# A change to a kernel

A Trainium2 kernel in raw Bass. Each change is traced through the code before it is run; then its result is given, and at the end why.

## The inputs

From the reference program:

~~~python
D_MODEL = 2048
BATCH = 1
SEQ = 256
DEPTH = 1
PLE_DIM = 256
EPS = 1e-6
CONV_CH = D_MODEL // 4
CONV_WIDTH = 31
GLA_HEADS = 4
GLA_DV = D_MODEL // 16
GLA_DK = GLA_DV // 2
GLA_GATE_RANK = 16
GLA_TAU = 16.0
GLA_CHUNK = 64
MOBA_HEADS = 8
MOBA_HD = D_MODEL // 16
MOBA_BLOCK = 256
MOBA_TOPK = 3
MOBA_Q_CHUNK = 64
N_BRANCH = 3
FFN_DIM = ((8 * D_MODEL // 3 + 255) // 256) * 256
FFN_CONV_WIDTH = 3
IN_SIZES = (2 * CONV_CH,
            GLA_HEADS * GLA_DK,
            GLA_HEADS * GLA_DK,
            GLA_HEADS * GLA_DV,
            GLA_HEADS * GLA_DV,
            GLA_GATE_RANK,
            MOBA_HEADS * MOBA_HD,
            MOBA_HEADS * MOBA_HD,
            MOBA_HEADS * MOBA_HD)
IN_COLS = sum(IN_SIZES)
kernel_name = "hybrid_conformer_gla_moba_block"
_drawn_inputs = setup_inputs
def setup_inputs(seed: int = 0) -> dict:
    key = jax.random.key(seed)
    ks = jax.random.split(key, 32)
    L, D, F = DEPTH, D_MODEL, FFN_DIM
    def w(k, shape, fan_in):
        return jax.random.normal(k, shape, jnp.float32) * (fan_in ** -0.5)
    def gain(k, shape):
        return 1.0 + 0.05 * jax.random.normal(k, shape, jnp.float32)
    def bias(k, shape):
        return 0.01 * jax.random.normal(k, shape, jnp.float32)
    return {
        "x": jax.random.normal(ks[0], (BATCH, SEQ, D), jnp.float32),
        "p": jax.random.normal(ks[1], (DEPTH, BATCH, SEQ, PLE_DIM), jnp.float32),
        "norm_mix_g": gain(ks[2], (L, D)),
        "w_in": w(ks[3], (L, D, IN_COLS), D),
        "conv_w": w(ks[4], (L, CONV_WIDTH, CONV_CH), CONV_WIDTH),
        "conv_b": bias(ks[5], (L, CONV_CH)),
        "conv_ln_g": gain(ks[6], (L, CONV_CH)),
        "conv_ln_b": bias(ks[7], (L, CONV_CH)),
        "w_conv_out": w(ks[8], (L, CONV_CH, D), CONV_CH),
        "gla_w_a2": w(ks[9], (L, GLA_GATE_RANK, GLA_HEADS * GLA_DK), GLA_GATE_RANK),
        "gla_b_a": bias(ks[10], (L, GLA_HEADS * GLA_DK)),
        "gla_norm_g": gain(ks[11], (L, GLA_DV)),
        "w_gla_out": w(ks[12], (L, GLA_HEADS * GLA_DV, D), GLA_HEADS * GLA_DV),
        "moba_q_norm_g": gain(ks[13], (L, MOBA_HD)),
        "moba_k_norm_g": gain(ks[14], (L, MOBA_HD)),
        "w_moba_out": w(ks[15], (L, MOBA_HEADS * MOBA_HD, D), MOBA_HEADS * MOBA_HD),
        "w_gate": w(ks[16], (L, D, N_BRANCH * D), D),
        "b_gate": bias(ks[17], (L, N_BRANCH * D)),
        "w_out": w(ks[18], (L, D, D), D),
        "norm_ffn_g": gain(ks[19], (L, D)),
        "w_up": w(ks[20], (L, D, 2 * F), D),
        "ffn_conv_w": w(ks[21], (L, FFN_CONV_WIDTH, 2 * F), FFN_CONV_WIDTH),
        "w_down": w(ks[22], (L, F, D), F),
        "norm_ple_g": gain(ks[23], (L, D)),
        "w_ple_gate": w(ks[24], (L, D, D), D),
        "w_ple": w(ks[25], (L, PLE_DIM, D), PLE_DIM),
    }
def setup_inputs(seed=0):
    import zlib
    import numpy as np
    out = dict(_drawn_inputs(seed))
    spreads = {}
    factors = {'conv_b': 8.0,
     'conv_ln_g': 3.001,
     'conv_ln_b': 27.555,
     'gla_b_a': 22.222,
     'gla_norm_g': 3.374,
     'moba_q_norm_g': 8.0,
     'moba_k_norm_g': 8.0,
     'b_gate': 8.0,
     'norm_ple_g': 26.56}
    for name, (base, spread) in spreads.items():
        noise = np.random.default_rng([zlib.crc32(name.encode()), seed]).standard_normal(out[name].shape)
        drawn = base * np.exp(spread * noise) if base else spread * noise
        out[name] = __import__('jax').numpy.asarray(drawn.astype(out[name].dtype))
    for name, factor in factors.items():
        out[name] = (out[name] * factor).astype(out[name].dtype)
    return out
~~~

## The kernel

This version passes the check below. Parts that the changes do not touch are left out, as marked.

~~~python
from contextlib import ExitStack
import numpy as np
import concourse.bass as bass
from concourse import mybir
F32 = mybir.dt.float32
F32R = mybir.dt.float32r
ALU = mybir.AluOpType
ACT = mybir.ActivationFunctionType
AX_X = mybir.AxisListType.X
P = 128
D = 2048
S = 256
TT = S // P
KD = D // P
EPS = 1e-6
CONV_CH = D // 4
TAPS = 31
GLA_HEADS, GLA_DK, GLA_DV, GLA_RANK, GLA_TAU, GLA_CHUNK = 4, 64, 128, 16, 16.0, 64
HEADS, HD = 8, 128
PLE = 256
FFN = 5632
FT = FFN // P
FFN_TAPS = 3
RING = 4
W = 512
CH = 1024
QD = 4
C_VAL, C_GATE, C_QK, C_GV, C_GR, C_GA, C_MQ, C_MK, C_MV = 0, 512, 1024, 1536, 2048, 2560, 2576, 3600, 4624
GROUPS = []
# ... lines 30 to 52 left out
FIRST = {(name, g): c0 for name, g, c0, _ in GROUPS}
LAST = {(name, g): c0 + k - 1 for name, g, c0, k in GROUPS}
NUMBER = {(name, g): n for n, (name, g, _, _) in enumerate(GROUPS)}
N_STRAIGHT = len(GROUPS)
U_H, U_A, U_B, U_C, U_P, U_M, U_X1, U_F, U_X2 = 0, 4, 5, 6, 14, 15, 19, 23, 34
R_MIX, R_CB, R_LG, R_LB, R_GLA, R_Q, R_K, R_BG, R_FFN, R_PLE, R_ALL = 0, 16, 20, 24, 28, 29, 30, 31, 79, 95, 111
MASKED = -1e30
def trunk(nc, x, p, norm_mix_g, w_in, conv_w, conv_b, conv_ln_g, conv_ln_b, w_conv_out,
# ... lines 61 to 67 left out
        return nc.alloc_sbuf_tensor_at(name, shape, dtype, offset=offset)
    def new(name, shape, dtype=F32):
        n = 4 * int(np.prod(shape[1:]))
        t = at(name, shape, dtype, top[0])
        top[0] += (n + 31) // 32 * 32
        return t
# ... lines 74 to 78 left out
    xT = new("xT", [P, KD, S])
    full = new("full", [P, 2, QD, S])
    ms = new("ms", [P, 8])
    par = new("par", [P, R_ALL])
    parh = new("parh", [P, R_ALL])
    cw = new("cw", [P, TAPS * QD])
    fw = new("fw", [P, FFN_TAPS, 2 * FT])
    ident = new("ident", [P, P])
# ... lines 87 to 92 stand in the diff
    assert arena + 90 * KB <= nc.sbuf_usable_end, (arena, nc.sbuf_usable_end)
# ... lines 94 to 101 stand in the diff
    a_hi = ar("a_hi", [P, QD, S], 16, F32R)
    a_lo = ar("a_lo", [P, QD, S], 20, F32R)
    sqm = ar("sqm", [P, QD, S], 24)
    masks = ar("masks", [P, 7, P], 28)
    merged = ar("merged", [P, KD, S], 0)
    yb = ar("yb", [P, KD, S], 16)
    mq = ar("mq", [P, HEADS, S], 32)
    mk = ar("mk", [P, HEADS, S], 40)
# ... lines 110 to 117 left out
    wa2 = ar("wa2", [GLA_RANK, S], 73)
    brow = ar("brow", [1, S], 74)
# ... lines 120 to 126 left out
    sc = ar("sc", [P, 2, 3 * P], 72)
    pT = ar("pT", [P, 2, 3 * P], 78)
    m_hi = ar("m_hi", [P, KD, S], 32, F32R)
# ... lines 130 to 136 stand in the diff
    upv = ar("upv", [P, QD, 2 + S], 4.25)
    cg = ar("cg", [P, QD, S], 8.5)
    cv = ar("cv", [P, QD, S], 12.5)
# ... lines 140 to 142 left out
    ple = ar("ple", [P, TT, D], 68.5)
# ... lines 144 to 146 left out
    acc = [nc.alloc_psum_tensor(f"acc{i}", [P, QD, S], F32) for i in range(2)]
    fa = nc.alloc_psum_tensor("fa", [P, 2, 512], F32)
    fb = nc.alloc_psum_tensor("fb", [P, 2, 512], F32)
    def flat(t):
        return t[:].rearrange("p a b -> p (a b)")
    def sem(name):
        return nc.alloc_semaphore(name)
    chunk_landed = [sem(f"chunk_landed{i}") for i in range(RING)]
# ... lines 155 to 165 stand in the diff
    act_step, dve_step, pool_step = sem("act_step"), sem("dve_step"), sem("pool_step")
    la_sums, la_abs, la_exp, la_ready = sem("la_sums"), sem("la_abs"), sem("la_exp"), sem("la_ready")
    bc_sums, bc_ready = sem("bc_sums"), sem("bc_ready")
    conv_ready, mean_sums, xc_ready, xcsq_ready, var_sums, yh_ready, ytanh_ready = (
        sem(n) for n in ("conv_ready", "mean_sums", "xc_ready", "xcsq_ready", "var_sums", "yh_ready", "ytanh_ready"))
    norm_sums, qk_normed = sem("norm_sums"), sem("qk_normed")
    exps_wanted, exps_ready, level_ready, level_sums, att_ready = (
        sem(n) for n in ("exps_wanted", "exps_ready", "level_ready", "level_sums", "att_ready"))
    gla_o, gla_osq, gla_oss, gla_r = sem("gla_o"), sem("gla_osq"), sem("gla_oss"), sem("gla_r")
    sc_sums, sc_ready, sc_exp, pr_ready, pr_turned, pT_ready, pv_sums = (
        sem(n) for n in ("sc_sums", "sc_ready", "sc_exp", "pr_ready", "pr_turned", "pT_ready", "pv_sums"))
# ... lines 177 to 201 left out
    NG_UP1 = N_STRAIGHT
    NG_DOWN1 = NG_UP1 + 2 * PAIRS1
    NG_UP2 = NG_DOWN1 + 4
# ... lines 205 to 214 stand in the diff
    def _(sp):
        def chunk(c, src, k, i=None, step=0):
            if i is not None:
                sp.wait_ge(chunk_split, i * step + (c - RING + 1))
            elif c >= RING:
# ... lines 220 to 233 stand in the diff
                if name in cols:
                    chunk(c, wi[j * 256:(j + 1) * 256, cols[name]:cols[name] + W], 2)
                elif name == "alow":
                    chunk(c, wi[j * 1024:(j + 1) * 1024, C_GA:C_GA + P], 8)
                elif name == "mv":
                    chunk(c, wi[j * 256:(j + 1) * 256, C_MV + g * W:C_MV + (g + 1) * W], 2)
                elif name in ("gA", "gB", "gC"):
# ... lines 241 to 276 left out
    def _(pool):
        nc.gpsimd.memset(ones[:], 1.0).then_inc(pool_step, 1)
        nc.gpsimd.memset(small[:, 15:16], -0.5).then_inc(pool_step, 1)
        pool.wait_ge(pool_step, 2)
        nc.gpsimd.affine_select(out=ident[:], in_=ones[:], compare_op=ALU.is_equal, fill=0.0, base=0,
                                pattern=[[-1, P]], channel_multiplier=1).then_inc(consts, 1)
        def rsqrt(n, cols):
            pool.wait_ge(ms_ready, n)
            nc.gpsimd.tensor_tensor(ms[:, 0:cols], ms[:, 0:cols], small[:, 15:16].to_broadcast([P, cols]),
                                    ALU.pow).then_inc(rs_ready, 1)
        n = 2
# ... lines 288 to 298 stand in the diff
        blocks = tri[:].rearrange("p (b n) -> p b n", n=GLA_CHUNK)
        nc.gpsimd.affine_select(out=blocks, in_=blocks, compare_op=ALU.is_ge, fill=0.0, base=0,
                                pattern=[[-GLA_CHUNK, P // GLA_CHUNK], [0, GLA_CHUNK]],
# ... lines 302 to 330 left out
    def _(pe):
# ... lines 332 to 335 left out
        def feature_chunk(c, s, a_h, a_l, kt, first, last, i=None, step=0):
            pe.wait_ge(chunk_split, c + 1 if i is None else i * step + (c + 1))
            for k in range(2):
                for j in range(QD):
                    w = slice(k * W + j * P, k * W + (j + 1) * P)
                    mm = products(acc[s][:, j, :], w_hi[:, c % RING, w], w_lo[:, c % RING, w],
# ... lines 342 to 344 left out
        def token_chunk(c, s, a_h, a_l, kt, first, last, i=None, step=0):
            pe.wait_ge(chunk_split, c + 1 if i is None else i * step + (c + 1))
            dst = flat(acc[s])
            for k in range(2):
                for t in range(TT):
# ... lines 350 to 354 left out
                    mm = nc.tensor.matmul(o, sl, w_hi[:, c % RING, w], start=False, stop=last and k == 1, skip_group_check=True)
            mm.then_inc(chunk_used, 1)
        def column_sums(dst, src, n, k):
            for j in range(k):
                mm = nc.tensor.matmul(dst, ones[:], src[:, j, :n], start=j == 0, stop=j == k - 1, skip_group_check=True)
            return mm
        def token_sums(dst, src):
            for j in range(QD):
                for t in range(TT):
                    mm = nc.tensor.matmul(dst[:, 2 * j + t:2 * j + t + 1], src[:, j, t * P:(t + 1) * P], ones[:, 0:1],
                                          start=True, stop=True, skip_group_check=True)
            return mm
        def token_total(dst, src):
            for t in range(TT):
                for j in range(QD):
                    mm = nc.tensor.matmul(dst[:, t:t + 1], src[:, j, t * P:(t + 1) * P], ones[:, 0:1],
                                          start=j == 0, stop=j == QD - 1, skip_group_check=True)
            return mm
        def spread(n, dst, k):
            pe.wait_ge(rs_ready, n)
            for j in range(k):
                for t in range(TT):
                    i_ = 2 * j + t
                    mm = nc.tensor.matmul(dst[:, i_ * P:(i_ + 1) * P], ms[:, i_:i_ + 1].broadcast_to([P, P]), ident[:],
                                          start=True, stop=True, skip_group_check=True)
            mm.then_inc(rs_spread, 1)
# ... lines 381 to 394 stand in the diff
                for t in range(TT):
                    k = 4 * q + j
                    mm = nc.tensor.transpose(dst[:, j, t * P:(t + 1) * P], xtok[:, t, k * P:(k + 1) * P], ident[:])
            mm.then_inc(xq_turned, 1)
        spread(1, flat(acc[1]), 1)
        levels = {66: 0}
        levels.update({71 + 4 * n: n for n in range(1, 9)})
        def gla_level(n):
# ... lines 403 to 409 left out
            for par_ in range(2):
                r = slice(64 * par_, 64 * par_ + 64)
                for hp in range(2):
                    if n < 8:
                        for t in range(TT):
                            w = slice(hp * S + t * P, hp * S + (t + 1) * P)
                            mm = nc.tensor.matmul(fb[:, par_, (2 * hp + t) * P:(2 * hp + t + 1) * P], k[r, w], q[r, w],
                                                  start=True, stop=True, skip_group_check=True)
                    else:
                        mm = nc.tensor.matmul(fb[:, par_, hp * P:(hp + 1) * P], k[r, hp * S:hp * S + P],
                                              q[r, hp * S + P:hp * S + S], start=True, stop=True, skip_group_check=True)
            mm.then_inc(level_sums, 1)
        def scores(h):
            if h == 0:
                pe.wait_ge(qk_normed, 4)
                pe.wait_ge(unit_full, U_B + 1)
# ... lines 426 to 440 stand in the diff
            if h == 0:
                for n in (0, 1):
                    wait_taken(pe, NUMBER["mv", n])
            else:
                pe.wait_ge(unit_full, U_C + h)
            nc.tensor.matmul(fb[:, 1, 0:S], mv[:, 0, h * HD:(h + 1) * HD], pT[:, h % 2, 0:S], start=True, stop=False, skip_group_check=True)
            nc.tensor.matmul(fb[:, 1, P:S], mv[:, 1, h * HD:(h + 1) * HD], pT[:, h % 2, S:S + P], start=False, stop=True,
                             skip_group_check=True).then_inc(pv_sums, 1)
        gb0 = FIRST["gB", 0]
        for c in range(UP1):
            name, g, j, n, number = GROUP_AT[c]
# ... lines 452 to 458 stand in the diff
                    wait_taken(pe, number - 2)
            first, last = j == 0, j == n - 1
            if name in ("val", "gate", "qk", "gr", "mq", "mk", "mq2", "mk2", "gA", "gB", "gC"):
# ... lines 462 to 464 left out
            elif name in ("gv", "mv"):
                token_chunk(c, s, h_hi, h_lo, 2 * j, first, last)
            elif name == "alow":
                pe.wait_ge(chunk_split, c + 1)
                for k in range(8):
                    w = slice(k * P, (k + 1) * P)
                    mm = products(acc[s][:, 0, :], w_hi[:, c % RING, w], w_lo[:, c % RING, w], h_hi[:, 8 * j + k, :],
# ... lines 472 to 479 left out
            elif name == "yC":
                pe.wait_ge(unit_split, U_C + 2 * j + 2)
                feature_chunk(c, s, c_hi, c_lo, 2 * j, first, last)
            elif name == "wout":
                pe.wait_ge(unit_split, U_M + j // 2 + 1)
# ... lines 485 to 493 stand in the diff
                mm.then_inc(la_sums, 1)
            if c == 36:
                pe.wait_ge(la_ready, 1)
                pe.wait_ge(consts, 2)
                for hp in range(2):
                    for t in range(TT):
                        mm = nc.tensor.matmul(fb[:, 0, hp * S + t * P:hp * S + (t + 1) * P],
                                              ex[:, t * S + hp * P:t * S + (hp + 1) * P], tri[:], start=True, stop=True, skip_group_check=True)
                mm.then_inc(bc_sums, 1)
            if c == 52:
                pe.wait_ge(conv_ready, 1)
                pe.wait_ge(bc_ready, 1)
                column_sums(fb[:, 0, 0:S], val, S, QD).then_inc(mean_sums, 1)
            if c == 58:
                pe.wait_ge(xcsq_ready, 1)
                token_total(fb[:, 1, :], tanhg).then_inc(var_sums, 1)
            if c == 60:
                spread(3, fb[:, 1, :], 1)
            for k, name_ in enumerate(("mq", "mk", "mq2", "mk2")):
                if c == LAST[name_, 0] + 6:
                    wait_taken(pe, NUMBER[name_, 0])
# ... lines 515 to 522 stand in the diff
                pe.wait_ge(att_ready, 1)
                pe.wait_ge(qk_normed, 4)
                for h in range(GLA_HEADS):
                    a = 2 * (h % 2) + h // 2
                    o = slice((h % 2) * S, (h % 2) * S + S)
                    nc.tensor.matmul(fa[:, h // 2, o], gv[:, 0, h * P:(h + 1) * P], att[:, a, 0:2, :].rearrange("p a b -> p (a b)"),
                                     start=h % 2 == 0, stop=False, skip_group_check=True)
                    mm = nc.tensor.matmul(fa[:, h // 2, o.start + P:o.stop], gv[:, 1, h * P:(h + 1) * P], att[:, a, 2, :],
                                          start=False, stop=True, skip_group_check=True)
                mm.then_inc(gla_o, 1)
            if c == 113:
                pe.wait_ge(gla_osq, 1)
# ... lines 535 to 548 stand in the diff
                for k in range(2):
                    for t in range(TT):
                        mm = nc.tensor.transpose(fa[:, 0, k * S + t * P:k * S + (t + 1) * P], ptok[:, t, k * P:(k + 1) * P], ident[:])
                mm.then_inc(p_turned, 1)
        pe.wait_ge(xsum_ready, 4)
        pe.wait_ge(unit_full, U_P + 1)
        token_total(fa_flat, sqsum).then_inc(xss, 1)
# ... lines 556 to 577 left out
        for g in range(4):
            number = NG_PLEG + g
            wait_taken(pe, number - 2)
            for j in range(8):
# ... lines 582 to 585 left out
                if g == 1 and j < 4:
                    if j == 1:
                        pe.wait_ge(ms_ready, 9)
                    if j >= 2:
                        pe.wait_ge(x2_taken, j - 1)
                    dst = fb if j % 2 == 0 else fa
                    for t in range(TT):
                        for k in range(QD):
                            mm = nc.tensor.transpose(dst[:, t, k * P:(k + 1) * P], xT[:, 4 * j + k, t * P:(t + 1) * P], ident[:])
                    mm.then_inc(x2_turned, 1)
            if g == 0:
                pe.wait_ge(xsum_ready, 8)
                token_total(fa_flat, sqsum).then_inc(xss, 1)
# ... lines 599 to 612 stand in the diff
        def high(c, i=None, step=0):
            highs[0] = c + 1 if i is None else i * step + (c + 1)
            if i is None:
                act.wait_ge(chunk_landed[c % RING], 16 * (c // RING + 1))
                if c >= RING:
                    act.wait_ge(chunk_used, c - RING + 1)
            else:
                act.wait_ge(chunk_landed[c % RING], i * (16 * step // RING) + 16 * (c // RING + 1))
                act.wait_ge(chunk_used, i * step + (c - RING + 1))
            A.copy(w_hi[:, c % RING, :], raw[:, c % RING, :]).then_inc(chunk_high, 1)
        def unit_to_high(u, src, dst, need=None):
            act.wait_ge(unit_full, u + 1 if need is None else need)
            A.copy(dst, src).then_inc(unit_high, 1)
# ... lines 626 to 640 stand in the diff
        def take(number, dst, src, scale=None):
            if scale is None:
                return A.copy(dst, src).then_inc(taken[number % 2], 1)
            return A.mul(dst, src, scale).then_inc(taken[number % 2], 1)
        gb0 = FIRST["gB", 0]
        for c in range(4, UP1 + 12):
            high(c)
            e = c - RING
            if e in GROUP_AT and e == LAST[GROUP_AT[e][:2]]:
# ... lines 650 to 655 left out
                elif name == "gate":
                    A.activation(tanhg[:], a[:], ACT.Tanh, scale=0.5).then_inc(taken[number % 2], 1)
# ... lines 658 to 662 left out
                elif name == "gv":
                    take(number, flat(gv), flat(a))
                elif name == "gr":
                    A.activation(tmpg[:], flat(a), ACT.Tanh, scale=0.5)
                    take(number, gr[:], a[:], 0.5)
# ... lines 668 to 674 stand in the diff
                elif name == "mv":
                    take(number, mv[:, :, g * W:(g + 1) * W], flat(a).rearrange("p (t n) -> p t n", t=TT))
                elif name == "yA":
                    take(number, merged[:, 4 * g:4 * g + 4, :], a[:], 0.5)
                elif name in ("yB", "yC"):
# ... lines 680 to 684 left out
                elif name in ("gA", "gB", "gC"):
# ... lines 686 to 690 left out
                    for j in range(QD):
                        col = R_BG + 16 * b + 4 * g + j
                        last = A.activation(gt[:, j, :], a[:, j, :], ACT.Tanh, bias=parh[:, col:col + 1], scale=0.5)
                    last.then_inc(taken[number % 2], 1)
                elif name == "ple":
                    take(number, ple[:, :, g * W:(g + 1) * W], flat(a).rearrange("p (t n) -> p t n", t=TT), 0.5)
            if c == 33:
# ... lines 698 to 704 stand in the diff
                act.wait_ge(bc_sums, 1)
                A.copy(bc[:], fb[:, 0, :]).then_inc(bc_ready, 1)
            if c == 57:
                earlier()
                act.wait_ge(xc_ready, 1)
                A.activation(tanhg[:], val[:], ACT.Square).then_inc(xcsq_ready, 1)
            if c == 66:
                earlier()
                act.wait_ge(yh_ready, 1)
                A.activation(tanhg[:], val[:], ACT.Tanh).then_inc(ytanh_ready, 1)
# ... lines 715 to 717 left out
            for n in range(1, 9):
                if c == 72 + 4 * n:
                    earlier()
                    act.wait_ge(exps_wanted, n)
                    A.activation(ex[:], ex[:], ACT.Exp).then_inc(exps_ready, 1)
            if c == 112:
                earlier()
                act.wait_ge(gla_o, 1)
                A.activation(tmpg[:], fa[:].rearrange("p b n -> p (b n)"), ACT.Square).then_inc(gla_osq, 1)
            if c == 120:
# ... lines 728 to 751 stand in the diff
            for g in range(4):
                if c == LAST["gC", g] + 5:
                    earlier()
                    unit(U_M + g)
                if c == LAST["wout", g] + 5:
# ... lines 757 to 761 left out
                    A.activation(sqx[:], xT[:, 4 * g:4 * g + 4, :], ACT.Square).then_inc(xsq_ready, 1)
# ... lines 763 to 805 left out
        for c in range(PLEG + 12, END + 4):
# ... lines 807 to 813 left out
            for g in range(4):
                if c == PLEG + 8 * g + (13 if g == 0 else 11):
# ... lines 816 to 820 left out
                    for t in range(TT):
                        last = A.activation(gt2[:, t, :], flat(acc[number % 2])[:, t * W:(t + 1) * W], ACT.Tanh,
                                            scale=small[:, 14 - t:15 - t])
                    last.then_inc(taken[number % 2], 1)
    @block.vector
    def _(dve):
        V = nc.vector
        steps = [0]
        def step(ins):
            ins.then_inc(dve_step, 1)
            steps[0] += 1
        def sync():
            dve.wait_ge(dve_step, steps[0])
        splits = [0]
        def earlier():
            dve.wait_ge(chunk_split, splits[0])
        def split(c, i=None, step=0):
            splits[0] = c + 1 if i is None else i * step + (c + 1)
            dve.wait_ge(chunk_high, c + 1 if i is None else i * step + (c + 1))
            V.tensor_tensor(w_lo[:, c % RING, :], raw[:, c % RING, :], w_hi[:, c % RING, :].bitcast(F32),
                            ALU.subtract).then_inc(chunk_split, 1)
        def unit(u):
            hi, lo, n = unit_dst(u)
            dve.wait_ge(unit_high, u + 1)
# ... lines 845 to 865 stand in the diff
                    dve.wait_ge(unit_split, q - 1)
                for j in range(QD):
                    k = 4 * q + j
                    last = V.scalar_tensor_tensor(full[:, q % 2, j, :], xT[:, k, :], par[:, R_MIX + k:R_MIX + k + 1],
                                                  rB[:], ALU.mult, ALU.mult)
# ... lines 871 to 879 left out
        def conv_tap(k):
            sync()
            for j in range(QD):
                src = apad[:, j, k:k + S]
# ... lines 884 to 886 left out
                else:
                    last = V.scalar_tensor_tensor(val[:, j, :], src, w, val[:, j, :], ALU.mult, ALU.add)
# ... lines 889 to 892 left out
        def level_exponents(n):
# ... lines 894 to 896 left out
            if n < 8:
# ... lines 898 to 901 left out
                if half < GLA_CHUNK:
                    last = V.tensor_tensor(e[:, :, 1, :], b[:, :, 1, :], end, ALU.subtract)
# ... lines 904 to 920 left out
        def level_add(n):
# ... lines 922 to 926 left out
            src = fb[:].rearrange("p b (h t n) -> p (b h) t n", h=2, t=TT)
            dst = att[:, :, 0:3:2, :]
# ... lines 929 to 933 left out
            if n == 1:
                dve.wait_ge(consts, 2)
            step(V.tensor_tensor(t, src, mask, ALU.mult))
            sync()
            step(V.tensor_tensor(dst, dst, t, ALU.add))
        gb0 = FIRST["gB", 0]
        norm_at = {}
        for k, name_ in enumerate(("mq", "mk", "mq2", "mk2")):
            norm_at[LAST[name_, 0] + 10] = (k, "ms")
# ... lines 943 to 949 stand in the diff
                earlier()
                conv_tap(c - 21)
            if c == 32:
                earlier()
                dve.wait_ge(la_sums, 1)
                z = fb[:, :, 0:S]
# ... lines 956 to 969 left out
            if c == 56:
                earlier()
                dve.wait_ge(mean_sums, 1)
                V.scalar_tensor_tensor(val[:], quad(fb[:, 0, 0:S]), -1.0 / CONV_CH, val[:], ALU.mult, ALU.add).then_inc(xc_ready, 1)
            if c in norm_at:
                k, what = norm_at[c]
                earlier()
# ... lines 977 to 995 stand in the diff
                for j in range(QD):
                    last = V.tensor_scalar(val[:, j, :], val[:, j, :], parh[:, R_LG + j:R_LG + j + 1],
                                           parh[:, R_LB + j:R_LB + j + 1], ALU.mult, ALU.add)
                last.then_inc(yh_ready, 1)
            if c == 68:
                earlier()
                dve.wait_ge(ytanh_ready, 1)
                V.scalar_tensor_tensor(full[:, U_A % 2, :, :], tanhg[:], 1.0, val[:], ALU.add, ALU.mult).then_inc(unit_full, 1)
# ... lines 1004 to 1019 left out
            if c == 113:
# ... lines 1021 to 1023 left out
                V.scalar_tensor_tensor(gr[:].rearrange("p j s -> p (j s)"), fa[:].rearrange("p b n -> p (b n)"),
                                       par[:, R_GLA:R_GLA + 1], gr[:].rearrange("p j s -> p (j s)"),
                                       ALU.mult, ALU.mult).then_inc(gla_r, 1)
            if c == 117:
                earlier()
                dve.wait_ge(gla_oss, 1)
# ... lines 1030 to 1045 stand in the diff
                    b = 2 + 6 * (h % 2)
                    dve.wait_ge(sc_sums, h + 1)
                    if h == 0:
# ... lines 1049 to 1072 stand in the diff
                    q = slice(4 * g, 4 * g + 4)
                    if c == LAST[name, g] + (6 if b < 2 else 5):
                        earlier()
                        wait_taken(dve, NUMBER[name, g])
                        if b == 0:
                            wait_taken(dve, NUMBER["yA", g])
                            V.scalar_tensor_tensor(merged[:, q, :], gt[:], 1.0, merged[:, q, :], ALU.add, ALU.mult).then_inc(gate_merged, 1)
# ... lines 1080 to 1097 left out
            for g in range(4):
# ... lines 1099 to 1116 left out
                if c == LAST["wout", g] + 6:
# ... lines 1118 to 1123 left out
                    V.tensor_tensor(sqsum[:], sqsum[:], sqx[:], ALU.add).then_inc(xsum_ready, 1)
            if c == UP1 + 2:
                earlier()
                dve.wait_ge(xss, 1)
# ... lines 1128 to 1134 stand in the diff
                sync()
        d0 = steps[0]
        def up(c0, pairs, group0, pair0, u0, d0):
            with dve.Fori(0, pairs) as i:
                def conv(src, dst, col, taps, done):
                    dve.wait_ge(tap_ready, i * 2 + taps)
                    for j in range(QD):
                        last = V.scalar_tensor_tensor(dst[:, j, :], src[:, j, 1:1 + S], fw[:, 1, bass.ds(i * QD + (col + j), 1)],
                                                      dst[:, j, :], ALU.mult, ALU.add)
                    last.then_inc(dve_step, 1)
                def conv2(src, dst, col, count, done):
                    dve.wait_ge(dve_step, i * 2 + count)
                    for j in range(QD):
                        last = V.scalar_tensor_tensor(dst[:, j, :], src[:, j, 0:S], fw[:, 0, bass.ds(i * QD + (col + j), 1)],
# ... lines 1149 to 1267 left out
~~~

## The check

Each version is built for the chip and then run in the instruction-level simulator with its race detector on. The run must end, and the outputs must be finite and agree with the reference within bounds. A version can fail by a data race, a semaphore race, a deadlock, NaN or inf, wrong values, a read of memory that it has not written, or a refusal by the build. The simulator fills memory that was never written with NaN and refuses most reads of bytes that still belong to an earlier tile.

## Change 1, to the kernel above

~~~diff
--- before.py
+++ after.py
@@ -87,6 +87,7 @@
     ones = new("ones", [P, P])
     tri = new("tri", [P, P])
     cmask = new("cmask", [P, 3, P])
+    rq = new("rq", [P, 2, 8])
     rB = new("rB", [P, S])
     small = new("small", [P, 16])
     arena = top[0]
@@ -94,8 +95,8 @@
     def ar(name, shape, kb, dtype=F32):
         return at(name, shape, dtype, arena + int(kb * KB))
     xtok = ar("xtok", [P, TT, D], 0)
-    junk = ar("junk", [P, D], 16)
-    pst = ar("pst", [P, 5, P], 32)
+    junk = ar("junk", [P, 4 * TT, W], 48)
+    pst = ar("pst", [P, 6, P], 32)
     val = ar("val", [P, QD, S], 0)
     tanhg = ar("tanhg", [P, QD, S], 4)
     apad = ar("apad", [P, QD, TAPS - 1 + S], 8)
@@ -130,7 +131,7 @@
     m_lo = ar("m_lo", [P, KD, S], 48, F32R)
     p_hi = ar("p_hi", [P, 2, S], 64, F32R)
     p_lo = ar("p_lo", [P, 2, S], 66, F32R)
-    ptok = ar("ptok", [P, TT, PLE], 70)
+    ptok = ar("ptok", [P, TT, PLE], 82)
     sqx = ar("sqx", [P, QD, S], 0)
     sqsum = ar("sqsum", [P, QD, S], 4)
     upg = ar("upg", [P, QD, 2 + S], 0)
@@ -155,11 +156,13 @@
     chunk_high, chunk_split, chunk_used = sem("chunk_high"), sem("chunk_split"), sem("chunk_used")
     taken = [sem("taken0"), sem("taken1")]
     unit_full, unit_high, unit_split = sem("unit_full"), sem("unit_high"), sem("unit_split")
-    x_landed, par_landed, p_landed = sem("x_landed"), sem("par_landed"), sem("p_landed")
+    x_landed = [sem(f"x_landed{q}") for q in range(4)]
+    gain_landed, par_landed, p_landed = sem("gain_landed"), sem("par_landed"), sem("p_landed")
     out_landed = [sem("out_landed0"), sem("out_landed1")]
     consts = sem("consts")
     ms_ready, rs_ready = sem("ms_ready"), sem("rs_ready")
-    par_sums, par_ready = sem("par_sums"), sem("par_ready")
+    gain_turned, gain_ready, par_turned, par_ready = (
+        sem(n) for n in ("gain_turned", "gain_ready", "par_turned", "par_ready"))
     ssq_ready = sem("ssq_ready")
     xq_turned, xq_taken = sem("xq_turned"), sem("xq_taken")
     rs_spread, rb_ready = sem("rs_spread"), sem("rb_ready")
@@ -205,10 +208,10 @@
     NG_DOWN2 = NG_UP2 + 2 * PAIRS2
     NG_PLEG = NG_DOWN2 + 4
     assert NG_UP1 % 2 == 0
-    rows = [(norm_mix_g[0], R_MIX), (conv_b[0], R_CB), (conv_ln_g[0], R_LG), (conv_ln_b[0], R_LB),
+    rows = [(conv_b[0], R_CB), (conv_ln_g[0], R_LG), (conv_ln_b[0], R_LB),
             (gla_norm_g[0], R_GLA), (moba_q_norm_g[0], R_Q), (moba_k_norm_g[0], R_K), (b_gate[0], R_BG),
             (norm_ffn_g[0], R_FFN), (norm_ple_g[0], R_PLE)]
-    PAR_DMAS = len(rows) + 1 + FFN_TAPS + 2
+    par_dmas = len(rows) + 1 + FFN_TAPS + 2
     block = nc.Block()
     block.__enter__()
     @block.sync
@@ -220,14 +223,15 @@
                 sp.wait_ge(chunk_split, c - RING + 1)
             sp.dma_start(raw[:, c % RING, :].rearrange("p (k n) -> p k n", k=k),
                          src.rearrange("(k p) n -> p k n", p=P)).then_inc(chunk_landed[c % RING], 16)
-        for t in range(TT):
-            sp.dma_start(xtok[:, t, :], x[0, t * P:(t + 1) * P, :]).then_inc(x_landed, 16)
+        for q in range(4):
+            sp.dma_start(xtok[:, :, q * W:(q + 1) * W],
+                         x[0, :, q * W:(q + 1) * W].rearrange("(t p) n -> p t n", p=P)).then_inc(x_landed[q], 16)
         wi, wg = w_in[0], w_gate[0]
         cols = {"val": C_VAL, "gate": C_GATE, "qk": C_QK, "gv": C_GV, "gr": C_GR, "mq": C_MQ,
                 "mk": C_MK, "mq2": C_MQ + W, "mk2": C_MK + W}
         for name, g, c0, n in GROUPS:
-            if name == "gC" and g == 0:
-                sp.wait_ge(chunk_used, FIRST["gC", 0])
+            if name == "gB" and g == 1:
+                sp.wait_ge(chunk_used, FIRST["gB", 0])
                 sp.dma_start(ptok[:], p[0, 0].rearrange("(t p) n -> p t n", p=P)).then_inc(p_landed, 16)
             for j in range(n):
                 c = c0 + j
@@ -288,11 +292,18 @@
         nc.gpsimd.memset(cmask[:], 0.0).then_inc(pool_step, 1)
         n += 1
         pool.wait_ge(pool_step, n)
-        for b in (1, 2):
+        for b in (0, 2):
             nc.gpsimd.affine_select(out=cmask[:, b, :], in_=cmask[:, b, :], compare_op=ALU.is_ge, fill=MASKED,
                                     base=0, pattern=[[-1, P]], channel_multiplier=1).then_inc(pool_step, 1)
             n += 1
         rsqrt(1, TT)
+        for v, r in rows:
+            pool.dma_start(pst[r:r + v.shape[0] // P, 0, :], v.rearrange("(r p) -> r p", p=P)).then_inc(par_landed, 16)
+        pool.dma_start(pst[0:TAPS * QD, 1, :], conv_w[0].rearrange("w (j p) -> (w j) p", p=P)).then_inc(par_landed, 16)
+        for k in range(FFN_TAPS):
+            pool.dma_start(pst[0:2 * FT, 2 + k, :], ffn_conv_w[0, k].rearrange("(r p) -> r p", p=P)).then_inc(par_landed, 16)
+        pool.dma_start(wa2[:], gla_w_a2[0]).then_inc(par_landed, 16)
+        pool.dma_start(brow[:], gla_b_a).then_inc(par_landed, 16)
         nc.gpsimd.memset(tri[:], 1.0 / GLA_TAU).then_inc(pool_step, 1)
         n += 1
         pool.wait_ge(pool_step, n)
@@ -381,14 +392,11 @@
         fa_flat = fa[:].rearrange("p b n -> p (b n)")
         fb_flat = fb[:].rearrange("p b n -> p (b n)")
         pe.wait_ge(consts, 1)
-        pe.wait_ge(par_landed, PAR_DMAS * 16)
-        flat0 = flat(acc[0])
-        for b, rows in enumerate((R_ALL, TAPS * QD, 2 * FT, 2 * FT, 2 * FT)):
-            mm = nc.tensor.transpose(flat0[:, b * P:b * P + rows], pst[0:rows, b, :], ident[0:rows, 0:rows])
-        mm.then_inc(par_sums, 1)
-        pe.wait_ge(x_landed, 16 * TT)
+        pe.wait_ge(gain_landed, 16)
+        nc.tensor.transpose(acc[0][:, 0, 0:KD], pst[0:KD, 5, :], ident[0:KD, 0:KD]).then_inc(gain_turned, 1)
         for q in range(4):
             dst = (fa if q % 2 == 0 else fb)[:].rearrange("p b (j s) -> p (b j) s", j=2)
+            pe.wait_ge(x_landed[q], 16)
             if q >= 2:
                 pe.wait_ge(xq_taken, q - 1)
             for j in range(QD):
@@ -426,15 +434,15 @@
                 pe.wait_ge(gla_r, 1)
             if h >= 2:
                 pe.wait_ge(sc_ready, h - 1)
-            nc.tensor.matmul(fa[:, h % 2, 0:S], mq[:, h, P:S], mk[:, h, :], start=True, stop=True, skip_group_check=True)
-            nc.tensor.matmul(fa[:, h % 2, S:S + P], mq[:, h, 0:P], mk[:, h, 0:P], start=True, stop=True,
+            nc.tensor.matmul(fa[:, h % 2, P:3 * P], mq[:, h, P:S], mk[:, h, :], start=True, stop=True, skip_group_check=True)
+            nc.tensor.matmul(fa[:, h % 2, 0:P], mq[:, h, 0:P], mk[:, h, 0:P], start=True, stop=True,
                              skip_group_check=True).then_inc(sc_sums, 1)
         def turn_probs(h):
             pe.wait_ge(pr_ready, h + 1)
             if h >= 1:
                 pe.wait_ge(pT_ready, h)
-            for dst, src in ((0, 2), (1, 0), (2, 1)):
-                mm = nc.tensor.transpose(fb[:, 0, dst * P:(dst + 1) * P], sc[:, h % 2, src * P:(src + 1) * P], ident[:])
+            for b in range(3):
+                mm = nc.tensor.transpose(fb[:, 0, b * P:(b + 1) * P], sc[:, h % 2, b * P:(b + 1) * P], ident[:])
             mm.then_inc(pr_turned, 1)
         def probs_v(h):
             pe.wait_ge(pT_ready, h + 1)
@@ -452,7 +460,7 @@
             s = number % 2
             if j == 0:
                 if c == 0:
-                    pe.wait_ge(par_ready, 1)
+                    pe.wait_ge(gain_ready, 1)
                 if c == FIRST["gate", 0]:
                     pe.wait_ge(rb_ready, 1)
                 if number >= 2:
@@ -485,9 +493,17 @@
                 feature_chunk(c, s, m_hi, m_lo, 2 * j, first, last)
             elif name == "ple":
                 token_chunk(c, s, p_hi, p_lo, 0, True, True)
+            if c == 10:
+                pe.wait_ge(par_landed, 16 * par_dmas)
+                pe.wait_ge(xq_taken, 4)
+                for b, (r0, r1) in enumerate(((R_CB, R_ALL), (0, TAPS * QD), (0, 2 * FT), (0, 2 * FT), (0, 2 * FT))):
+                    if b == 0:
+                        r0 = 0
+                    mm = nc.tensor.transpose(fb_flat[:, b * P:b * P + r1], pst[0:r1, b, :], ident[0:r1, 0:r1])
+                mm.then_inc(par_turned, 1)
             if c == 28:
                 wait_taken(pe, NUMBER["alow", 0])
-                pe.wait_ge(xq_taken, 4)
+                pe.wait_ge(par_ready, 1)
                 for t in range(TT):
                     nc.tensor.matmul(fb[:, t, 0:S], alow[:, t * P:(t + 1) * P], wa2[:], start=True, stop=False, skip_group_check=True)
                     mm = nc.tensor.matmul(fb[:, t, 0:S], ones[0:1, :], brow[:], start=False, stop=True, skip_group_check=True)
@@ -515,8 +531,8 @@
                     if k:
                         pe.wait_ge(qk_normed, k)
                     token_sums(fa_flat, sqm).then_inc(norm_sums, 1)
-                if c == LAST[name_, 0] + 8:
-                    spread((2, 4, 5, 6)[k], fa_flat, 4)
+                if c == LAST[name_, 0] + 8 and k % 2:
+                    spread((4, 6)[k // 2], fa_flat, 4)
             if c in levels:
                 gla_level(levels[c])
             if c == 108:
@@ -535,14 +551,14 @@
                 token_sums(fb_flat, tmpg[:].rearrange("p (j s) -> p j s", j=QD)).then_inc(gla_oss, 1)
             if c == 115:
                 spread(7, fb_flat, 4)
-            if gb0 <= c < gb0 + 32:
-                i = c - gb0
-                if i % 4 == 0:
+            i = c - gb0
+            if 0 <= i < 33:
+                if i % 4 == 0 and i:
+                    probs_v(i // 4 - 1)
+                if i % 4 == 0 and i < 32:
                     scores(i // 4)
-                if i % 4 == 2:
+                if i % 4 == 3:
                     turn_probs(i // 4)
-                if i % 4 == 3:
-                    probs_v(i // 4)
             if c == FIRST["gC", 0] + 4:
                 pe.wait_ge(p_landed, 16)
                 pe.wait_ge(sc_ready, HEADS)
@@ -599,14 +615,8 @@
     @block.scalar
     def _(act):
         A = nc.scalar
-        for v, r in rows:
-            n = v.shape[0] // P
-            act.dma_start(pst[r:r + n, 0, :], v.rearrange("(r p) -> r p", p=P)).then_inc(par_landed, 16)
-        act.dma_start(pst[0:TAPS * QD, 1, :], conv_w[0].rearrange("w (j p) -> (w j) p", p=P)).then_inc(par_landed, 16)
-        for k in range(FFN_TAPS):
-            act.dma_start(pst[0:2 * FT, 2 + k, :], ffn_conv_w[0, k].rearrange("(r p) -> r p", p=P)).then_inc(par_landed, 16)
-        act.dma_start(wa2[:], gla_w_a2[0]).then_inc(par_landed, 16)
-        act.dma_start(brow[:], gla_b_a).then_inc(par_landed, 16)
+        act.dma_start(pst[0:KD, 5, :], norm_mix_g[0].rearrange("(r p) -> r p", p=P)).then_inc(gain_landed, 16)
+        act.dma_start(pst[0:KD, 0, :], norm_mix_g[0].rearrange("(r p) -> r p", p=P)).then_inc(gain_landed, 16)
         highs = [0]
         def earlier():
             act.wait_ge(chunk_high, highs[0])
@@ -626,15 +636,14 @@
         def unit(u):
             hi, _, n = unit_dst(u)
             unit_to_high(u, full[:, u % 2, 0:n, :], hi)
-        act.wait_ge(x_landed, 16 * TT)
-        for t in range(TT):
-            A.activation(junk[:], xtok[:, t, :], ACT.Square, accum_out=small[:, t:t + 1]).then_inc(ssq_ready, 1)
-            if t == 0:
-                act.wait_ge(ssq_ready, 1)
+        act.wait_ge(consts, 1)
+        A.activation(rB[:, 0:P], ones[:], ACT.Tanh).then_inc(act_step, 1)
         for q in range(4):
-            act.wait_ge(xq_turned, q + 1)
-            A.copy(xT[:, 4 * q:4 * q + 4, :].rearrange("p j s -> p (j s)"),
-                   (fa if q % 2 == 0 else fb)[:].rearrange("p b n -> p (b n)")).then_inc(xq_taken, 1)
+            act.wait_ge(x_landed[q], 16)
+            for t in range(TT):
+                last = A.activation(junk[:, 2 * q + t, :], xtok[:, t, q * W:(q + 1) * W], ACT.Square,
+                                    accum_out=small[:, 4 * t + q:4 * t + q + 1])
+        last.then_inc(ssq_ready, 1)
         for c in range(4):
             high(c)
             unit(U_H + c)
@@ -668,7 +677,7 @@
                 elif name in ("mq", "mk", "mq2", "mk2"):
                     k = ("mq", "mk", "mq2", "mk2").index(name)
                     dst = (mq, mk)[k % 2]
-                    A.copy(dst[:, 4 * (k // 2):4 * (k // 2) + 4, :], a[:])
+                    A.mul(dst[:, 4 * (k // 2):4 * (k // 2) + 4, :], a[:], par[:, R_Q + k % 2:R_Q + k % 2 + 1])
                     if k:
                         act.wait_ge(norm_sums, k)
                     A.activation(sqm[:], a[:], ACT.Square).then_inc(taken[number % 2], 1)
@@ -698,7 +707,7 @@
                 earlier()
                 act.wait_ge(la_abs, 1)
                 A.activation(lqk[:, 0:2 * S], lqk[:, 0:2 * S], ACT.Exp, scale=-1.0).then_inc(act_step, 1)
-                act.wait_ge(act_step, 1)
+                act.wait_ge(act_step, 2)
                 A.activation(lqk[:, 0:2 * S], lqk[:, 0:2 * S], ACT.Ln, bias=1.0).then_inc(la_exp, 1)
             if c == 40:
                 earlier()
@@ -728,24 +737,25 @@
                 earlier()
                 unit(U_B)
             i = c - gb0
-            if 0 <= i < 36:
+            if 0 <= i < 38:
                 earlier()
                 if i % 4 == 3 and i // 4 < HEADS:
                     h = i // 4
                     act.wait_ge(sc_ready, h + 1)
-                    b = 8 * (h % 2)
-                    A.activation(sc[:, h % 2, 0:S], sc[:, h % 2, 0:S], ACT.Exp, bias=small[:, 2 + 6 * (h % 2):3 + 6 * (h % 2)],
-                                 scale=HD ** -0.5, accum_out=small[:, 4 + 6 * (h % 2):5 + 6 * (h % 2)])
-                    A.activation(sc[:, h % 2, S:S + P], sc[:, h % 2, S:S + P], ACT.Exp, bias=small[:, 3 + 6 * (h % 2):4 + 6 * (h % 2)],
-                                 scale=HD ** -0.5, accum_out=small[:, 5 + 6 * (h % 2):6 + 6 * (h % 2)]).then_inc(sc_exp, 1)
-                if i % 4 == 1 and i >= 5:
-                    h = (i - 5) // 4
+                    b = 2 + 6 * (h % 2)
+                    for t, w in ((0, slice(0, P)), (1, slice(P, 3 * P))):
+                        last = A.activation(sc[:, h % 2, w], sc[:, h % 2, w], ACT.Exp, bias=small[:, b + t:b + t + 1],
+                                            scale=rq[:, h // 4, 2 * (h % 4) + t:2 * (h % 4) + t + 1],
+                                            accum_out=small[:, b + 2 + t:b + 3 + t])
+                    last.then_inc(sc_exp, 1)
+                if i % 4 == 2 and i >= 6:
+                    h = (i - 6) // 4
                     act.wait_ge(pr_turned, h + 1)
                     if h >= 2:
                         act.wait_ge(pv_sums, h - 1)
                     A.copy(pT[:, h % 2, :], fb[:, 0, 0:3 * P]).then_inc(pT_ready, 1)
-                if i % 4 == 2 and i >= 6:
-                    unit(U_C + (i - 6) // 4)
+                if i % 4 == 0 and i >= 8:
+                    unit(U_C + i // 4 - 2)
             if c == FIRST["gC", 0] + 9:
                 earlier()
                 unit(U_P)
@@ -845,21 +855,21 @@
             V.tensor_tensor(lo, full[:, u % 2, 0:n, :], hi.bitcast(F32), ALU.subtract).then_inc(unit_split, 1)
         def quad(a):
             return a.unsqueeze(1).broadcast_to([P, QD, S])
-        dve.wait_ge(par_sums, 1)
-        flat0 = flat(acc[0])
-        V.tensor_copy(par[:], flat0[:, 0:R_ALL])
-        V.tensor_scalar(parh[:], flat0[:, 0:R_ALL], 0.5, None, ALU.mult)
-        V.tensor_copy(cw[:], flat0[:, P:P + TAPS * QD])
-        fsrc = flat0[:, 2 * P:5 * P].rearrange("p (w n) -> p w n", w=FFN_TAPS)
-        V.tensor_scalar(fw[:, :, 0:FT], fsrc[:, :, 0:FT], 0.5, None, ALU.mult)
-        V.tensor_copy(fw[:, :, FT:2 * FT], fsrc[:, :, FT:2 * FT]).then_inc(par_ready, 1)
-        dve.wait_ge(ssq_ready, 2)
-        V.tensor_scalar(ms[:, 0:TT], small[:, 0:TT], 1.0 / D, EPS, ALU.mult, ALU.add).then_inc(ms_ready, 1)
+        dve.wait_ge(gain_turned, 1)
+        V.tensor_copy(par[:, 0:KD], acc[0][:, 0, 0:KD]).then_inc(gain_ready, 1)
+        for q in range(4):
+            dve.wait_ge(xq_turned, q + 1)
+            V.tensor_copy(xT[:, 4 * q:4 * q + 4, :].rearrange("p j s -> p (j s)"),
+                          (fa if q % 2 == 0 else fb)[:].rearrange("p b n -> p (b n)")).then_inc(xq_taken, 1)
+        dve.wait_ge(ssq_ready, 1)
+        step(V.tensor_reduce(ms[:, 0:TT], small[:, 0:4 * TT].rearrange("p (t q) -> p t q", t=TT), AX_X, ALU.add))
+        sync()
+        V.tensor_scalar(ms[:, 0:TT], ms[:, 0:TT], 1.0 / D, EPS, ALU.mult, ALU.add).then_inc(ms_ready, 1)
         dve.wait_ge(rs_spread, 1)
         V.tensor_copy(rB[:], acc[1][:, 0, :]).then_inc(rb_ready, 1)
         dve.wait_ge(rb_ready, 1)
         dve.wait_ge(xq_taken, 4)
-        dve.wait_ge(par_ready, 1)
+        dve.wait_ge(gain_ready, 1)
         for q in range(5):
             if q < 4:
                 if q >= 2:
@@ -943,7 +953,17 @@
             norm_at[LAST[name_, 0] + 12] = (k, "scale")
         for c in range(4, UP1 + 12):
             split(c)
+            if c == 14:
+                dve.wait_ge(par_turned, 1)
+                flat0 = fb[:].rearrange("p b n -> p (b n)")
+                V.tensor_copy(par[:, KD:R_ALL], flat0[:, KD:R_ALL])
+                V.tensor_scalar(parh[:], flat0[:, 0:R_ALL], 0.5, None, ALU.mult)
+                V.tensor_copy(cw[:], flat0[:, P:P + TAPS * QD])
+                fsrc = flat0[:, 2 * P:5 * P].rearrange("p (w n) -> p w n", w=FFN_TAPS)
+                V.tensor_scalar(fw[:, :, 0:FT], fsrc[:, :, 0:FT], 0.5, None, ALU.mult)
+                V.tensor_copy(fw[:, :, FT:2 * FT], fsrc[:, :, FT:2 * FT]).then_inc(par_ready, 1)
             if c == 20:
+                dve.wait_ge(par_ready, 1)
                 earlier()
                 glu()
             if 21 <= c < 21 + TAPS:
@@ -977,19 +997,20 @@
                 if what == "ms":
                     dve.wait_ge(norm_sums, k + 1)
                     V.tensor_scalar(ms[:], fa[:, 0, 0:8], 1.0 / HD, EPS, ALU.mult, ALU.add).then_inc(ms_ready, 1)
+                elif k % 2 == 0:
+                    dve.wait_ge(rs_ready, (2, 5)[k // 2])
+                    V.tensor_scalar(rq[:, k // 2, :], ms[:], HD ** -0.5, None, ALU.mult).then_inc(qk_normed, 1)
                 else:
-                    dve.wait_ge(rs_spread, (2, 4, 5, 6)[k])
-                    dst = (mq, mk)[k % 2][:, 4 * (k // 2):4 * (k // 2) + 4, :]
-                    V.scalar_tensor_tensor(dst, dst, par[:, R_Q + k % 2:R_Q + k % 2 + 1],
-                                           fa[:].rearrange("p b (j s) -> p (b j) s", j=2),
-                                           ALU.mult, ALU.mult).then_inc(qk_normed, 1)
+                    dve.wait_ge(rs_spread, (3, 4)[k // 2])
+                    dst = mk[:, 4 * (k // 2):4 * (k // 2) + 4, :]
+                    V.tensor_tensor(dst, dst, fa[:].rearrange("p b (j s) -> p (b j) s", j=2), ALU.mult).then_inc(qk_normed, 1)
             if c == 62:
                 earlier()
                 dve.wait_ge(var_sums, 1)
                 V.tensor_scalar(ms[:, 0:TT], fb[:, 1, 0:TT], 1.0 / CONV_CH, EPS, ALU.mult, ALU.add).then_inc(ms_ready, 1)
             if c == 64:
                 earlier()
-                dve.wait_ge(rs_spread, 3)
+                dve.wait_ge(rs_spread, 2)
                 dve.wait_ge(xc_ready, 1)
                 step(V.tensor_tensor(val[:], val[:], quad(fb[:, 1, 0:S]), ALU.mult))
                 sync()
@@ -1030,16 +1051,15 @@
                 V.tensor_scalar(ms[:], fb[:, 0, 0:8], 1.0 / GLA_DV, EPS, ALU.mult, ALU.add).then_inc(ms_ready, 1)
             if c == 119:
                 earlier()
-                dve.wait_ge(rs_spread, 7)
+                dve.wait_ge(rs_spread, 5)
                 dve.wait_ge(gla_r, 1)
                 V.tensor_tensor(full[:, U_B % 2, :, :], gr[:], fb[:].rearrange("p b (j s) -> p (b j) s", j=2), ALU.mult).then_inc(unit_full, 1)
             if c == 121:
                 earlier()
                 unit(U_B)
             i = c - gb0
-            if 0 <= i < 36:
-                if i % 4 != 1:
-                    earlier()
+            if 0 <= i < 38:
+                earlier()
                 if i % 4 == 3 and i // 4 < HEADS:
                     h = i // 4
                     s_ = sc[:, h % 2, :]
@@ -1049,24 +1069,25 @@
                         dve.wait_ge(chunk_used, gb0)
                     step(V.tensor_tensor(s_, fa[:, h % 2, 0:3 * P], cmask[:].rearrange("p a b -> p (a b)"), ALU.add))
                     sync()
-                    V.tensor_reduce(small[:, b:b + 1], s_[:, 0:S], AX_X, ALU.max)
-                    step(V.tensor_reduce(small[:, b + 1:b + 2], s_[:, S:S + P], AX_X, ALU.max))
+                    V.tensor_reduce(small[:, b:b + 1], s_[:, 0:P], AX_X, ALU.max)
+                    step(V.tensor_reduce(small[:, b + 1:b + 2], s_[:, P:3 * P], AX_X, ALU.max))
                     sync()
-                    V.tensor_scalar(small[:, b:b + 2], small[:, b:b + 2], -HD ** -0.5, None, ALU.mult).then_inc(sc_ready, 1)
-                if i % 4 == 0 and i >= 4:
+                    V.scalar_tensor_tensor(small[:, b:b + 2], small[:, b:b + 2], -1.0,
+                                           rq[:, h // 4, 2 * (h % 4):2 * (h % 4) + 2], ALU.mult, ALU.mult).then_inc(sc_ready, 1)
+                if i % 4 == 0 and 4 <= i < 36:
                     h = i // 4 - 1
                     b = 4 + 6 * (h % 2)
                     dve.wait_ge(sc_exp, h + 1)
                     step(V.reciprocal(small[:, b:b + 2], small[:, b:b + 2]))
                     sync()
-                    V.tensor_scalar(sc[:, h % 2, 0:S], sc[:, h % 2, 0:S], small[:, b:b + 1], None, ALU.mult)
-                    V.tensor_scalar(sc[:, h % 2, S:S + P], sc[:, h % 2, S:S + P], small[:, b + 1:b + 2], None, ALU.mult).then_inc(pr_ready, 1)
-                if i % 4 == 2 and i >= 6:
-                    h = (i - 6) // 4
+                    V.tensor_scalar(sc[:, h % 2, 0:P], sc[:, h % 2, 0:P], small[:, b:b + 1], None, ALU.mult)
+                    V.tensor_scalar(sc[:, h % 2, P:3 * P], sc[:, h % 2, P:3 * P], small[:, b + 1:b + 2], None, ALU.mult).then_inc(pr_ready, 1)
+                if i % 4 == 0 and i >= 8:
+                    h = i // 4 - 2
                     dve.wait_ge(pv_sums, h + 1)
                     V.tensor_copy(full[:, (U_C + h) % 2, 0, :], fb[:, 1, 0:S]).then_inc(unit_full, 1)
-                if i % 4 == 3 and i >= 7:
-                    unit(U_C + (i - 7) // 4)
+                if i % 4 == 1 and i >= 9:
+                    unit(U_C + (i - 9) // 4)
             for b in range(3):
                 for g in range(4):
                     name = "g" + "ABC"[b]
@@ -1128,7 +1149,7 @@
                 V.tensor_scalar(ms[:, 0:TT], fa[:, 0, 0:TT], 1.0 / D, EPS, ALU.mult, ALU.add).then_inc(ms_ready, 1)
             if c == UP1 + 3:
                 earlier()
-                dve.wait_ge(rs_spread, 8)
+                dve.wait_ge(rs_spread, 6)
                 step(V.tensor_copy(rB[:], fa[:, 0, 0:S]))
                 V.memset(upg[:, :, 0:2], 0.0)
                 step(V.memset(upv[:, :, 0:2], 0.0))
~~~

### Trace

1. Hunks in order.
- `rq` [P,2,8] is new. `junk` becomes [P,8,512] at 48. `pst` gets a sixth block. `ptok` moves to 82.
- `x_landed` becomes four semaphores. `gain_landed`, `gain_turned`, `gain_ready` and `par_turned` are new.
- `rows` loses the mix gain.
- SP loads x by column quarter and issues `ptok` at gB group 1.
- Pool masks blocks 0 and 2, and issues the parameter DMAs.
- PE turns the gain into `acc[0]`, and turns the parameters into `fb` at c == 10.
- The score layout in `fa` becomes 0:P and P:3P, and the turns go block by block.
- Two spreads are dropped. The probs schedule shifts.
- ACT issues two gain DMAs, runs a warm-up Tanh into `rB`, squares by quarter, multiplies mq/mk by their gain, and scales Exp by `rq`.
- DVE takes the `xT` copies, the late parameter copies at c == 14, `rq`, and renumbered `rs_spread` waits.

2. Space. `rq` takes 64 bytes per partition. `junk` spans 48 to 64 KB (8 × 512 × 4 = 16 KB). `pst` spans 32 to 35 KB. `xtok` is 0 to 16. `ptok` covers 82 to 84 KB, clear of `pT` (78 to 81) and inside the 90 KB of the assert. The buffers in the omitted lines cannot be checked.

3. x quarters. Each `x_landed[q]` gets one DMA and one threshold of 16, so PE and ACT each have an exact wait. DVE waits `xq_turned` q + 1 and increments `xq_taken`. PE waits `xq_taken` q − 1 before reusing `fa` or `fb`. The waits close.

4. The gain path. ACT issues:
`pst[0:KD, 5, :] ... .then_inc(gain_landed, 16)`
`pst[0:KD, 0, :] ... .then_inc(gain_landed, 16)`.
There is no wait between them, so both are in flight and the semaphore will end at 32. PE runs `pe.wait_ge(gain_landed, 16)` and then transposes `pst[0:KD, 5, :]`. Is 16 specific to the first DMA? The Trainium skill's DMA page says completion is not FIFO per issuing engine, and that two DMAs in flight sharing one semaphore can fill each other's count. With 16 partitions each DMA posts up to 16 separate increments. Eight from each, or all 16 from the second, meet the threshold while rows of block 5 are still missing. Different increments can meet this wait.

5. The second gain DMA's reader. At c == 10 PE waits `par_landed` at `16 * par_dmas`. `rows` has 9 entries, so the sum is 9 + 1 + 3 + 2 = 15, matching the 15 pool DMAs. It then transposes `pst[0:r1, 0, :]` with r1 = 111 and r0 forced to 0, so it reads rows 0 to 15, which the second gain DMA writes. No printed line waits for `gain_landed` at 32, and the pool increments are on another semaphore. That read is also unordered with its writer, which is a data race later in the run. In time the DMA will almost surely have landed, so values are probably right.

6. Parameter turn. Columns run to 4·128 + 88 = 600. Blocks 0 to 3 fill bank 0 of `fb` and block 4 starts bank 1, so no transpose crosses a bank. PE waits `xq_taken` 4 first. DVE at c == 14 waits `par_turned`, and PE waits `par_ready` at c == 28 before it writes `fb` again. Could pool stall? Its DMAs follow `rsqrt(1, TT)`, which needs `ms_ready` 1 from DVE after `ssq_ready`. None of that needs c == 10, so no cycle forms.

7. Warm-up Tanh. It reads `ones` after `consts` 1, which follows `pool_step` 2. It writes `rB`. DVE writes `rB` only after `ssq_ready`, whose increment is on a later ACT instruction in a strict FIFO queue. The `act_step` threshold rises from 1 to 2 to match the extra increment.

8. Spread counts. The calls that remain are initial (1), variance (2), mk (3), mk2 (4), GLA (5), final (6). The DVE waits are 1, 2, `(3, 4)[k // 2]`, 5 and 6. For even k, `rq` waits `rs_ready` 2 or 5. DVE reads `ms` there before its own next write of `ms`. These agree.

9. Attention algebra. `sc` block 0 is query tile 0 with key tile 0. Blocks 1 and 2 are query tile 1 with key tiles 0 and 1. The masks on 0 and 2 are the two diagonals. `rq[:, h // 4, 2 * (h % 4) + t]` matches the 2j + t order of `token_sums`. The bias is −max·rq, so Exp sees rq(s − max). The turned blocks give `pT` 0:S for `mv` tile 0 and S:S+P for tile 1, as `probs_v` uses them. The values hold.

10. Attention schedule, h = 0. PE scores at i = 0, DVE sums and ACT exps at 3, DVE scales at 4 for the PE turn at 3. ACT's `high` at i = 6 needs PE's chunk 3, done before PE blocks in the turn. `probs_v(0)` follows PE's chunk 4. Middle, h = 3: `probs_v` at 16 waits `unit_full` U_C + 3, raised by DVE at i = 16, which needs only earlier chunks. Last, h = 7: `probs_v` at 32, the copy to `full` and the high at 36, the split at 37, all below 38. No deadlock appears.

11. Weighing. Most of the change is consistent. Two faults share one cause, the duplicated gain DMA. The wait of 16 on a semaphore that two unordered DMAs raise is met at PE's opening, on every schedule. The unordered read of `pst` rows 0 to 15 comes at c == 10. The forecast is a semaphore race on `gain_landed`, with a data race as the second candidate should the checker treat the two completions as ordered.

Verdict before the run: it fails with a semaphore race (chance of passing: 8 in 100).

### Result

The version failed with a semaphore race.

~~~text
SemaphoreRace: PE (I-1536) waits for semaphore $116 gain_landed >= 16, which can be met by Activation (I-10609) (incremented it to 16) and also by Activation (I-10610) (incremented it to 32): on hardware the wait may pass after either.
~~~

## Trying a fix

Steps 4 and 5 found this. The message's I-10609 and I-10610 are the two ACT gain DMAs, taking `gain_landed` to 16 and 32. Block 5 needs that semaphore alone. The block 0 rows need counting in `par_landed`, so returning the gain to `rows` mends both reads.

~~~diff
--- before.py
+++ after.py
@@ -209,5 +209,5 @@
     NG_PLEG = NG_DOWN2 + 4
     assert NG_UP1 % 2 == 0
-    rows = [(conv_b[0], R_CB), (conv_ln_g[0], R_LG), (conv_ln_b[0], R_LB),
+    rows = [(norm_mix_g[0], R_MIX), (conv_b[0], R_CB), (conv_ln_g[0], R_LG), (conv_ln_b[0], R_LB),
             (gla_norm_g[0], R_GLA), (moba_q_norm_g[0], R_Q), (moba_k_norm_g[0], R_K), (b_gate[0], R_BG),
             (norm_ffn_g[0], R_FFN), (norm_ple_g[0], R_PLE)]
@@ -617,5 +617,4 @@
         A = nc.scalar
         act.dma_start(pst[0:KD, 5, :], norm_mix_g[0].rearrange("(r p) -> r p", p=P)).then_inc(gain_landed, 16)
-        act.dma_start(pst[0:KD, 0, :], norm_mix_g[0].rearrange("(r p) -> r p", p=P)).then_inc(gain_landed, 16)
         highs = [0]
         def earlier():
~~~

`gain_landed` now ends at 16, raised by one DMA. `rows` has 10 entries, so `par_dmas` is 16 and PE waits for 256, which needs every Pool DMA, including the one that fills `pst` rows 0 to 15. That closes the race and the unordered read. No space changes. The risk is a second fault the first one hid, such as an `act_step` threshold or a buffer overlap in lines left out. The printed counts agree, so a pass is likely. Chance of passing: 79 in 100.

The patched version passed the check.

The run confirms that the build, the race detector and the values accept the patched version; it was not run on a chip. The patch cures the fault: `gain_landed` has one increment left, and block 0's first 16 rows count toward `par_landed`. It gives up ACT's early issue of those rows, which Pool now loads after `rsqrt(1, TT)`. No run tested the change's other hunks alone. A wait for 32 on `gain_landed` at PE's opening would also cover both reads (not run).

## Why change 1 failed

In this kernel PE's wait for 16 on `gain_landed` is sound only if the increment it does not count is ordered after the wait or after the counted one. The second gain DMA was ordered after neither. The message says what follows for this wait: on hardware it may pass after either. Before the change, PE waited for `PAR_DMAS * 16`, the sum of all the parameter DMAs, so no later increment could stand in for an earlier one.

A chip could give wrong values. The Trainium skill's DMA page says that completion is not FIFO per issuing engine, and that two in-flight DMAs sharing one semaphore can fill each other's count. PE could turn stale rows into the mix gain (not run).

The trace in hindsight. The forecast was right. Step 4 decided it, with the shared semaphore, the missing wait between the DMAs and the threshold of 16.

One detail in step 10 is false: "ACT's `high` at i = 6 needs PE's chunk 3". `high` waits `chunk_used` at `c - RING + 1`, so with RING = 4 it needs the chunk at i = 2. The conclusion of that step is unaffected.

One case in step 4 is false too: "all 16 from the second" cannot meet the threshold while rows of block 5 are missing. Both DMAs come from ACT and cover 16 partitions, so they use the same 16 engines, and an engine's semaphore write lands only after all its earlier writes, the first DMA's data among them. Eight from each can leave rows missing, so the race stands.

Step 5 named a second fault, the unordered read of block 0 rows 0 to 15. The message does not report it. The patched version lacks it, because those rows now count toward `par_landed`. Its pass also bears out the conclusions of steps 6 to 10 in the simulator. Steps 2 and 8 rested partly on left-out lines.

To carry over. When a change adds a second DMA on a semaphore that a reader awaits at 16, check that the second's increment is ordered after the reader's wait or after the first's increment, or else that the reader waits for the sum of both. Check also that every reader of the second DMA's bytes has a wait that covers it.
